# A change to a kernel

A Trainium2 kernel in Tile. Each change is traced through the code before it is run; then its result is given, and at the end why.

## The inputs

From the reference program:

~~~python
D_MODEL = 1024
BATCH = 1
SEQ = 256
DEPTH = 2
GRID_W = 64
CTX_LEN = 256
CHUNK = 128
Q_BLOCK = 128
NORM_EPS = 1e-6
ROPE_THETA = 10000.0
SSD_HEADS = 16
SSD_HEAD_DIM = 64
SSD_INNER = SSD_HEADS * SSD_HEAD_DIM
SSD_GROUPS = 2
SSD_STATE = 128
SSD_CONV = 3
SSD_CONV_CH = SSD_INNER + 2 * SSD_GROUPS * SSD_STATE
RET_HEADS = 4
RET_QK_DIM = 128
RET_V_DIM = 256
RET_QK = RET_HEADS * RET_QK_DIM
RET_INNER = RET_HEADS * RET_V_DIM
EVEN_IN = SSD_INNER + SSD_CONV_CH + 2 * SSD_HEADS + 2 * RET_QK + 2 * RET_INNER
EVEN_MIX = SSD_INNER + RET_INNER
DIFF_HEADS = 8
DIFF_HEAD_DIM = 64
DIFF_V_DIM = 2 * DIFF_HEAD_DIM
DIFF_INNER = DIFF_HEADS * DIFF_V_DIM
ODD_IN = 3 * DIFF_INNER
FFN_DENSE = 2816
N_EXPERTS = 8
TOP_K = 2
FFN_EXPERT = 3584
kernel_name = "hybrid_ssd_retention_diffattn_moe_dit"
~~~

The reference program's inputs, by name, type and shape:

~~~text
x: float32 [1, 256, 1024]
c: float32 [1, 1024]
ctx: float32 [1, 256, 1024]
c_ctx: float32 [1024]
even_w_mod: float32 [1, 1024, 6144]
even_b_mod: float32 [1, 6144]
even_norm1: float32 [1, 1024]
even_norm2: float32 [1, 1024]
even_w_in: float32 [1, 1024, 5664]
even_conv_w: float32 [1, 3, 1536]
even_conv_b: float32 [1, 1536]
even_dt_bias: float32 [1, 2, 16]
even_a_log: float32 [1, 2, 16]
even_d: float32 [1, 16]
even_ssd_norm: float32 [1, 1024]
even_ret_decay: float32 [1, 2, 4]
even_w_out: float32 [1, 2048, 1024]
even_ffn_gate: float32 [1, 1024, 2816]
even_ffn_up: float32 [1, 1024, 2816]
even_ffn_down: float32 [1, 2816, 1024]
odd_w_mod: float32 [1, 1024, 6144]
odd_b_mod: float32 [1, 6144]
odd_norm1: float32 [1, 1024]
odd_norm2: float32 [1, 1024]
odd_w_in: float32 [1, 1024, 3072]
odd_q_norm: float32 [1, 64]
odd_k_norm: float32 [1, 64]
odd_lambda: float32 [1, 4, 64]
odd_subln: float32 [1, 128]
odd_w_out: float32 [1, 1024, 1024]
odd_router: float32 [1, 1024, 8]
odd_exp_gate: float32 [1, 8, 1024, 3584]
odd_exp_up: float32 [1, 8, 1024, 3584]
odd_exp_down: float32 [1, 8, 3584, 1024]
~~~

## The kernel

This version passes the check below. Parts that the changes do not touch are left out, as marked.

~~~python
import math
from contextlib import ExitStack
import numpy as np
import concourse.bass as bass
import concourse.tile as tile
from concourse import mybir
from concourse._compat import with_exitstack
F32 = mybir.dt.float32
F32R = mybir.dt.float32r
BF16 = mybir.dt.bfloat16
I32 = mybir.dt.int32
AF = mybir.ActivationFunctionType
ALU = mybir.AluOpType
AX = mybir.AxisListType
PSUM = bass.MemoryType.PSUM
P = 128
D = 1024
KD = D // P
TT = 4
EPS = 1e-6
FFN = 2816
NE = 8
CAP = P
HALF = 64
ORDER = (0, 1, 7, 2, 6, 3, 5, 4)
SLOTS = (HALF,) + (CAP,) * 3 + (HALF,) * 4
FE = 3584
LAM_INIT = 0.8 - 0.6 * math.exp(-0.3)
C_ID, C_LE, C_GE, C_ONE, C_IO, C_FOLD, C_TIE = 0, 128, 256, 384, 512, 640, 672
Z_RF, Z_RB, Z_L1, Z_LB, Z_COS, Z_SIN, Z_CS = 0, 128, 256, 384, 512, 768, 1024
O_C, O_S, O_N = 0, 128, 256
ONE = ("q8", "msb", "m0", "m1", "s1", "s2", "s5")
# ... lines 33 to 61 left out
def _units(w, cols=512, ks=2):
    k, n = w.shape
    return np.ascontiguousarray(
        w.reshape(k // (ks * P), ks, P, n // cols, cols).transpose(3, 0, 2, 1, 4)
    ).reshape(n // cols, k // (ks * P), P, ks * cols)
def _cols(v):
    return np.ascontiguousarray(v.reshape(-1, P).T)
# ... lines 69 to 118 left out
class Net:
    def __init__(self, ctx, tc, a, out):
        self.tc, self.nc, self.a, self.out = tc, tc.nc, a, out
        pool = lambda n, b=1, **k: ctx.enter_context(tc.tile_pool(name=n, bufs=b, **k))
        self.pc = pool("con")
        self.pb = pool("big")
        self.pw = pool("wts")
        self.ps = pool("scr")
        self.pp = pool("psm", space=PSUM)
        self.pd = pool("spl", space=bass.MemoryType.DRAM)
    def big(self, slot, shape=(P, 4096), dt=F32, name=None):
        return self.pb.tile(list(shape), dt, name=name or f"big{slot}", tag=f"big{slot}")
    def scr(self, tag, shape=(P, 512), dt=F32, bufs=None):
        bufs = bufs or (1 if tag in ONE else 2)
        return self.ps.tile(list(shape), dt, name=tag, tag=tag, bufs=bufs)
    def mm(self, i):
        return self.pp.tile([P, 512], F32, name=f"mm{i}", tag=f"mm{i}", bufs=1)
    def acc(self):
        return self.pp.tile([P, 512], F32, name="acc", tag="acc", bufs=2)
    def tr(self):
        return self.pp.tile([P, 512], F32, name="tr", tag="tr", bufs=2)
    def rep(self, name, lo, n, parts=P):
        ap = self.a[name]
        return bass.AP(tensor=ap.tensor, offset=ap.offset + lo, ap=[[0, parts], [1, n]])
    def wraw(self, ap):
        t = self.pw.tile([P, 1024], F32, name="raw", tag="raw", bufs=5)
        self.loaded = self.nc.sync.dma_start(t, ap)
        return t
    def wsplit(self, raw):
        nc = self.nc
        hi = self.pw.tile([P, 1024], F32R, name="hi", tag="hi", bufs=3)
        lo = self.pw.tile([P, 1024], F32R, name="lo", tag="lo", bufs=3)
        nc.scalar.activation(hi, raw, AF.Copy)
        nc.vector.tensor_tensor(lo, raw, hi.bitcast(F32), op=ALU.subtract)
        return hi, lo
    def halves(self, ap):
        for u in range(ap.shape[0]):
            yield u, self.wraw(ap[u])
    def mm3(self, ps, lh, ll, rh, rl, first, last, skip=False):
        mm = self.nc.tensor.matmul
        mm(ps, lh, rh, start=first, stop=False, skip_group_check=skip)
        mm(ps, lh, rl, start=False, stop=False, skip_group_check=skip)
        mm(ps, ll, rh, start=False, stop=last, skip_group_check=skip)
# ... lines 162 to 164 left out
        def part(u, w, ts):
            for kk in range(2):
                hh, hl = h(2 * u + kk)
                c = slice(512 * kk, 512 * kk + 512)
                for t in ts:
                    if t not in ps:
                        ps[t] = self.mm(bank0 + list(toks).index(t))
                    s = slice(P * t, P * t + P)
                    self.mm3(ps[t], hh[:, s], hl[:, s], w[0][:, c], w[1][:, c], u + kk == 0, u == nu - 1 and kk == 1)
# ... lines 174 to 190 left out
        def part(u, w, s):
            for kk in range(2):
                hh, hl = h(2 * u + kk)
                for f in range(4):
                    if f not in ps:
                        ps[f] = self.mm(f)
                    c = slice(512 * kk + P * f, 512 * kk + P * f + P)
                    self.mm3(ps[f][:, s], w[0][:, c], w[1][:, c], hh[:, s], hl[:, s],
                             u + kk + s.start == 0, u == nu - 1 and kk == 1, lead > 0)
# ... lines 200 to 230 left out
    def mod_cols(self, ap, j):
        ap = ap[:, 0:2 * KD] if j < 4 else ap[:, 4 * j:4 * j + 4]
        ap = ap.rearrange("p (s k) r -> p s k r", s=2)
        return ap[:, :, 2 * j:2 * j + 2, :] if j < 4 else ap
    def mod_put(self, layer, j, src, n, lo=0):
        v = self.nc.vector
        mod, bias = self.mods[layer]
        dst = self.mod_cols(mod[:, :, lo:lo + n], j)
        v.tensor_reduce(dst, src, axis=AX.X, op=ALU.add)
        v.tensor_tensor(dst, dst, self.mod_cols(bias[:, :, None], j).to_broadcast([P, 2, 2, n]), op=ALU.add)
# ... lines 241 to 287 left out
    def row(self, layer, part, which, out):
        nc = self.nc
        mod = self.mods[layer][0]
        for j in range(2):
            pt = self.tr()
            for f in range(4):
                k = KD * part + 4 * j + f
                nc.tensor.transpose(pt[:, P * f:P * f + P], mod[:, k, which:which + 1].to_broadcast([P, P]), self.ident)
            nc.scalar.activation(out[:, 512 * j:512 * j + 512], pt, AF.Copy)
    def gates(self, layer, part, n=2):
        self.g = self.scr("q8", (P, 2, D))
        for i in range(n):
            self.row(layer, part, i, self.g[:, i, :])
# ... lines 301 to 314 left out
    def modulated(self, layer, part, x, norm, hh, hl, xn):
        nc = self.nc
        v = nc.vector
        A = self.pc.tile([P, KD, 2], F32, name="Acol", tag="Acol", bufs=2)
        mod = self.mods[layer][0]
        def rows(i):
            self.norm_rows([x[:, t, :] for t in (2 * i, 2 * i + 1)], [xn[:, t, :] for t in (2 * i, 2 * i + 1)])
# ... lines 322 to 340 left out
    def load_const(self, name, tag=None):
        t = self.pc.tile(list(self.a[name].shape), F32, name=name, tag=tag or name)
        self.nc.sync.dma_start(t, self.a[name])
        return t
    def start(self):
# ... lines 346 to 350 left out
        self.cond = self.pc.tile([P, KD, 32], F32, name="cond32")
# ... lines 352 to 358 left out
        self.mods = {n: (self.pc.tile([P, 48, 2], F32, name=n + "_mod"), self.load_const(n + "_bmod"))
# ... lines 360 to 375 left out
    def run(self):
        self.start()
        self.layer0()
        self.layer1()
        self.experts()
def weave(*gens):
    gens = [[g, n, 0] for g, n in gens]
    while gens:
        e = min(gens, key=lambda e: (e[2] + 0.5) / e[1])
        try:
            next(e[0])
            e[2] += 1
        except StopIteration:
            gens.remove(e)
def drain(*gens):
    for g in gens:
        for _ in g:
            pass
class Layer0(Net):
    def consts0(self):
# ... lines 396 to 399 left out
        self.small = self.pc.tile([P, 88], F32, name="small")
# ... lines 401 to 403 left out
        self.gl = self.pc.tile([P, 256], F32R, name="gl")
# ... lines 405 to 415 left out
    def layer0(self):
# ... lines 417 to 428 left out
        def copy_v(j):
            def f(t, ps):
                nc.scalar.activation(self.rv[:, t, 512 * j:512 * j + 512], ps, AF.Copy)
            return f
        def fill():
            yield from self.tok_block(unit(3), h, self.rope_q)
            yield from self.tok_block(unit(4), h, self.rope_k)
            for j in range(2):
                yield from self.tok_block(unit(5 + j), h, copy_v(j))
            yield from self.tok_block(unit(7), h, self.spill(0, 0))
            yield from self.tok_block(unit(8), h, self.spill(0, 1))
        def fill2():
            yield from self.tok_block(unit(9), h, self.spill(1, 0))
        self.zg = self.pd.tile([2, 2, TT, P, 512], F32, name="zg")
# ... lines 443 to 474 left out
        def gate_up(g):
            ah = self.big(slots[g][0], (P, KD, 512), F32R, "ah")
            al = self.big(slots[g][1], (P, KD, 512), F32R, "al")
            act[g] = (ah, al)
            for b in range(*groups[g]):
                yield from self.feat_block(a["ffn_gu"][b], h2, lead=0 if b else 3, evac=
                                           lambda ps, b=b: self.swiglu(ps, ah, al, 2 * (b - groups[g][0])))
        def down(g):
            ah, al = act[g]
            for j in range(2):
                yield from self.tok_block(a["ffn_d"][j, slice(*groups[g])], lambda k: (ah[:, k, :], al[:, k, :]),
                                          self.add_x(j), tail=3 * (g + j == 3))
        def ffn():
            yield from gate_up(0)
            self.gates("even", 5)
            yield from gate_up(1)
            yield from down(0)
            yield from gate_up(2)
            yield from down(1)
            self.last = down(2)
            for _ in range(3):
                yield next(self.last)
        weave((ffn(), 63), (self.adaln_v("odd", range(0, 12)), 52))
    def passage(self, block, before, rows, cols):
        for _ in range(before + 2):
            next(block)
        rows(0)
        next(block)
        for k in range(0, KD, 2):
            cols(k, 0)
        drain(block)
        rows(1)
        for k in range(0, KD, 2):
            cols(k, 1)
    def spill(self, i, j):
        nc = self.nc
        def f(t, ps):
            u = self.scr("s4", bufs=2)
            nc.scalar.activation(u, ps, AF.Copy)
            nc.sync.dma_start(self.zg[i, j, t], u)
        return f
    def gated(self, i, y):
        nc = self.nc
        for t in range(TT):
            for j in range(2):
                u = self.scr("s3")
                nc.sync.dma_start(u, self.zg[i, j, t])
                nc.scalar.activation(u, u, AF.Silu)
                w = y[:, t, 512 * j:512 * j + 512]
                nc.vector.tensor_tensor(w, w, u, op=ALU.mult)
    def swiglu(self, ps, ah, al, f0):
        nc = self.nc
        for i in range(2):
            sg = self.scr("s0")
            nc.scalar.activation(sg, ps[i], AF.Silu)
            t = self.scr("s3")
            nc.vector.tensor_tensor(t, sg, ps[2 + i], op=ALU.mult)
            nc.scalar.activation(ah[:, f0 + i, :], t, AF.Copy)
            nc.vector.tensor_tensor(al[:, f0 + i, :], t, ah[:, f0 + i, :].bitcast(F32), op=ALU.subtract)
    def add_x(self, j):
        nc = self.nc
        c = slice(512 * j, 512 * j + 512)
        def f(t, ps):
            u = self.scr("s3")
            nc.vector.tensor_tensor(u, ps, self.g[:, 0 if t >= 2 else 1, c], op=ALU.mult)
            nc.vector.tensor_tensor(self.x[:, t, c], self.x[:, t, c], u, op=ALU.add)
        return f
# ... lines 542 to 582 left out
    def dt_part(self, h):
# ... lines 584 to 602 left out
        N = TT * 32
        n3 = lambda ap: ap.rearrange("p (t c) -> p t c", c=32)
        bc = lambda lo: self.small[:, None, lo:lo + 32].to_broadcast([P, TT, 32])
        new = lambda n, dt=F32: pc.tile([P, N], dt, name=n)
# ... lines 607 to 620 left out
        ea = pc.tile([P, 32], F32, name="ea")
# ... lines 622 to 637 left out
        self.ex = pc.tile([P, 3 * N], F32, name="dt_ex")
# ... lines 639 to 734 left out
    def rope_q(self, t, ps):
        o = self.scr("s4")
        self.rope(ps, t, o)
        self.heads_T(t, o, self.qT)
    def rope_k(self, t, ps):
        o = self.rk[:, t, :]
        self.rope(ps, t, o)
        self.heads_T(t, o, self.kT)
    def heads_T(self, t, o, dst):
        nc = self.nc
        pt = self.tr()
        for h in range(4):
            nc.tensor.transpose(pt[:, P * h:P * h + P], o[:, P * h:P * h + P], self.ident)
        nc.scalar.activation(dst[:, :, P * t:P * t + P], pt.rearrange("p (h t) -> p h t", h=4), AF.Copy)
    def retention(self):
# ... lines 750 to 753 left out
        lam = pc.tile([P, 8], F32, name="rlam")
        nc.scalar.activation(lam, self.small[:, 80:88], AF.Exp)
        v.tensor_scalar(lam, lam, -1.0, None, op0=ALU.mult)
        tot = pc.tile([P, 8], F32, name="rtot")
        nc.scalar.activation(tot, lam, AF.Exp, scale=float(P))
        kf = pc.tile([P, 8], F32, name="rkf")
# ... lines 760 to 798 left out
                        nc.tensor.matmul(pt[:, 256 * j:256 * j + 256], kt[:, P * j:P * j + P],
                                         self.rv[:, c, 512 * hp + 256 * j:512 * hp + 256 * j + 256],
                                         start=True, stop=True)
                    new = hin[d][:, n, :]
                    if n:
                        o = 4 * d + 2 * hp
                        v.tensor_tensor(two(new), two(hin[d][:, n - 1, :]),
                                        tot[:, o:o + 2, None].to_broadcast([P, 2, 256]), op=ALU.mult)
                        v.tensor_tensor(new, new, pt, op=ALU.add)
                    else:
                        v.tensor_copy(new, pt)
                    before[d][order[d][n + 1]] = new
            yield
            for c in range(TT):
                cs = slice(P * c, P * c + P)
                pt = self.tr()
                for j in range(2):
                    nc.tensor.matmul(pt[:, P * j:P * j + P], self.kT[:, 2 * hp + j, cs], self.qT[:, 2 * hp + j, cs],
                                     start=True, stop=True)
                m = self.scr("m1", (P, 2, P))
                v.tensor_tensor(m, two(pt[:, 0:256]), dec, op=ALU.mult)
                py = self.acc()
                for j in range(2):
                    w = slice(256 * j, 256 * j + 256)
                    prod = [(m[:, j], self.rv[:, c, 512 * hp + 256 * j:512 * hp + 256 * j + 256])]
                    prod += [(qs[j, d][:, cs], before[d][c][:, w]) for d in range(2) if c in before[d]]
                    for i, (l, r) in enumerate(prod):
                        nc.tensor.matmul(py[:, w], l, r, start=i == 0, stop=i == len(prod) - 1)
                junk = self.scr("s5", (P, D), BF16)
                ss = self.scr("oss", (P, 2))
                rs = self.scr("ors", (P, 2))
                for j in range(2):
                    nc.scalar.activation(junk[:, 0:256], py[:, 256 * j:256 * j + 256], AF.Square,
                                         accum_out=ss[:, j:j + 1])
                self.rstd(rs, ss, 2, 1.0 / 256)
                v.tensor_tensor(two(self.rv[:, c, vs]), two(py), rs[:, :, None].to_broadcast([P, 2, 256]), op=ALU.mult)
                yield
class Layer1(Layer0):
    def layer1(self):
        nc, a = self.nc, self.a
        v = nc.vector
        n1 = self.load_const("odd_n1", "even_n1")
        odd = self.scr("m0", (P, O_N))
        nc.sync.dma_start(odd, a["odd"])
        gn = self.scr("m1", (P, 256))
        nc.sync.dma_start(gn, self.rep("qkn", 0, 256))
        knc = self.load_const("knc")
        sub = self.load_const("subln")
        self.tabs = self.pc.tile([P, 4, 128], F32, name="tabs", tag="zer")
        for i in range(4):
            lo = O_C if i % 2 == 0 else O_S
            v.tensor_tensor(self.tabs[:, i, :].rearrange("p (t c) -> p t c", t=2),
                            odd[:, lo:lo + 128].rearrange("p (t c) -> p t c", t=2),
                            gn[:, None, 64 * i:64 * i + 64].to_broadcast([P, 2, 64]), op=ALU.mult)
        v.tensor_scalar(self.tabs[:, 0:2, :], self.tabs[:, 0:2, :], 0.125, None, op0=ALU.mult)
        v.tensor_scalar(sub, sub, 1.0 - LAM_INIT, None, op0=ALU.mult)
        lt = self.scr("s1", (P, 256))
        nc.sync.dma_start(lt, self.rep("lam", 0, 256))
        l4 = lt.rearrange("p (a b c) -> p a b c", a=2, b=2)
        lp = self.scr("s2", (P, 2, 64))
        v.tensor_tensor(lp, l4[:, :, 0], l4[:, :, 1], op=ALU.mult)
        l2 = self.pc.tile([P, 2], F32, name="lam2")
        v.tensor_reduce(l2, lp, axis=AX.X, op=ALU.add)
        nc.scalar.activation(l2, l2, AF.Exp)
        self.lam = self.pc.tile([P, 1], F32, name="lam1")
        v.tensor_tensor(self.lam, l2[:, 0:1], l2[:, 1:2], op=ALU.subtract)
        v.tensor_scalar(self.lam, self.lam, -1.0, -LAM_INIT, op0=ALU.mult, op1=ALU.add)
        hh = self.big(2, (P, KD, 512), F32R, "hh1")
        hl = self.big(3, (P, KD, 512), F32R, "hl1")
        self.passage(self.last, 0, *self.modulated("odd", 0, self.x, n1, hh, hl, self.big(4, (P, TT, D), name="xn")))
        h = lambda k: (hh[:, k, :], hl[:, k, :])
        self.kT1 = self.big(0, (P, 8, 512), name="kT1")
        b1 = self.big(1, name="b1")
        self.qT1 = b1[:, 0:2048].rearrange("p (h t) -> p h t", h=8)
        self.o = b1[:, 2048:4096].rearrange("p (t c) -> p t c", t=2)
        self.v1 = self.big(5, (P, TT, D), name="v1")
        unit = lambda j: a["w_qkv"][j]
        stage = self.o.rearrange("p t c -> p (t c)").rearrange("p (n c) -> p n c", c=512)
        def staged(t, ps):
            nc.scalar.activation(stage[:, t], ps, AF.Copy)
            return stage[:, t]
        def k_evac(j):
            def f(t, ps):
                n = self.qk_norm(staged(t, ps), t - 2, 2)
                self.put_T(n, self.kT1[:, 4 * j:4 * j + 4, P * t:P * t + P], knc if t < 2 else None)
            return f
        def q_evac(j):
            def f(t, ps):
                n = self.qk_norm(staged(t, ps), t - 2, 0)
                self.put_T(n, self.qT1[:, 4 * j:4 * j + 4, P * t - 256:P * t - 128], None)
            return f
        def v_evac(j):
            def f(t, ps):
                nc.scalar.activation(self.v1[:, t, 512 * j:512 * j + 512], ps, AF.Copy)
            return f
        for j in range(2):
            drain(self.tok_block(unit(2 + j), h, k_evac(j), lead=3 * (j == 0)))
        for j in range(2):
            drain(self.tok_block(unit(j), h, q_evac(j), toks=(2, 3), bank0=2 * j))
        for j in range(2):
            drain(self.tok_block(unit(4 + j), h, v_evac(j)))
        self.gates("odd", 2, 1)
        self.sub = sub
        self.o_ss, self.o_eps = (self.pc.tile([P, 2, 2, 4], F32, name=n) for n in ("o_ss", "o_eps"))
        self.attention(range(0, 4))
        oh = self.oh = self.big(4, (P, 2, KD, 256), F32R, "oh")
        self.attended(0)
        self.experts_room()
        self.attention(range(4, 8))
        self.attended(1)
        ps = [self.mm(i) for i in range(4)]
        add = [self.add_x(j) for j in range(2)]
        for group in ([(u, j)] for u, j in ((0, 0), (0, 1), (1, 0), (1, 1), (2, 0))), [[(2, 1), (3, 0), (3, 1)]]:
            for pieces in group:
                w = {(u, j): self.wsplit(self.wraw(a["w_out1"][j, u])) for u, j in pieces}
                for t in range(2):
                    q = slice(P * t, P * t + P)
                    for u, j in pieces:
                        hi, lo = w[u, j]
                        for kk in range(2):
                            k = 2 * u + kk
                            c = slice(512 * kk, 512 * kk + 512)
                            self.mm3(ps[2 * t + j], oh[:, 0, k, q], oh[:, 1, k, q], hi[:, c], lo[:, c],
                                     k == 0, k == KD - 1)
        for t in range(2):
            for j in range(2):
                add[j](t + 2, ps[2 * t + j])
        weave((self.choose(0), 3), (self.choose(1), 3))
    def attended(self, i):
        nc = self.nc
        v = nc.vector
        hs = slice(4 * i, 4 * i + 4)
        rs = self.scr("ors", (P, 8))
        ss, ep = (ap[:, i].rearrange("p t h -> p (t h)") for ap in (self.o_ss, self.o_eps))
        self.rstd(rs, ss, 8, 1.0 / P, ep)
        for t in range(2):
            o = self.o[:, t, 512 * i:512 * i + 512].rearrange("p (h c) -> p h c", h=4)
            v.tensor_tensor(o, o, rs[:, 4 * t:4 * t + 4, None].to_broadcast([P, 4, P]), op=ALU.mult)
        for k in range(4 * i, 4 * i + 4, 2):
            pt = self.tr()
            for kk in range(2):
                for t in range(2):
                    c = 256 * kk + P * t
                    nc.tensor.transpose(pt[:, c:c + P], self.o[:, t, P * (k + kk):P * (k + kk) + P], self.ident)
            p3 = pt.rearrange("p (k s) -> p k s", k=2)
            k2 = slice(k, k + 2)
            nc.scalar.activation(self.oh[:, 0, k2, :], p3, AF.Copy, scale=self.sub)
            v.scalar_tensor_tensor(self.oh[:, 1, k2, :], p3, self.sub, self.oh[:, 0, k2, :].bitcast(F32),
                                   op0=ALU.mult, op1=ALU.subtract)
    def qk_norm(self, ps, lat, tab):
        nc = self.nc
        v = nc.vector
        g = lambda ap: ap.rearrange("p (h c) -> p h c", c=64)
        sq = self.scr("s0")
        nc.scalar.activation(sq, ps, AF.Square)
        ss = self.scr("oss", (P, 8))
        rs = self.scr("ors", (P, 8))
        v.tensor_reduce(ss, g(sq), axis=AX.X, op=ALU.add)
        self.rstd(rs, ss, 8, 1.0 / 64)
        n = self.scr("s3")
        v.tensor_tensor(g(n), g(ps), rs[:, :, None].to_broadcast([P, 8, 64]), op=ALU.mult)
        if lat >= 0:
            c, s = (self.tabs[:, tab + i, 64 * lat:64 * lat + 64] for i in range(2))
            u = self.scr("s4")
            u4, n4 = (ap.rearrange("p (h a b c) -> p h a b c", h=8, a=2, b=2) for ap in (u, n))
            s4 = s.rearrange("p (a b c) -> p a b c", a=2, b=2)
            for b in range(2):
                v.tensor_tensor(u4[:, :, :, b, :], n4[:, :, :, 1 - b, :],
                                s4[:, None, :, b, :].to_broadcast([P, 8, 2, 16]), op=ALU.mult)
            v.tensor_tensor(g(n), g(n), c[:, None, :].to_broadcast([P, 8, 64]), op=ALU.mult)
            v.tensor_tensor(n, n, u, op=ALU.add)
        return n
    def put_T(self, n, dst, scale):
        nc = self.nc
        pt = self.tr()
        for h in range(4):
            nc.tensor.transpose(pt[:, P * h:P * h + P], n[:, P * h:P * h + P], self.ident)
        p3 = pt.rearrange("p (h t) -> p h t", h=4)
        if scale is None:
            nc.scalar.activation(dst, p3, AF.Copy)
        else:
            nc.scalar.activation(dst, p3, AF.Copy, scale=scale)
    def attention(self, heads):
        nc = self.nc
        v = nc.vector
        for h in heads:
            for t in range(2):
                qs = slice(P * t, P * t + P)
                st = self.scr("ast", (P, 6))
                p = []
                for m in range(2):
                    r = slice(64 * m, 64 * m + 64)
                    ps = self.mm(2 * t + m)
                    nc.tensor.matmul(ps, self.qT1[r, h, qs], self.kT1[r, h, :], start=True, stop=True)
                    v.tensor_reduce(st[:, m:m + 1], ps, axis=AX.X, op=ALU.max, negate=True)
                    e = self.scr(f"s{3 * m}")
                    nc.scalar.activation(e, ps, AF.Exp, bias=st[:, m:m + 1], accum_out=st[:, 2 + m:3 + m])
                    p.append(e)
                v.reciprocal(st[:, 4:5], st[:, 3:4])
                v.scalar_tensor_tensor(st[:, 5:6], st[:, 2:3], self.lam, st[:, 4:5], op0=ALU.mult, op1=ALU.mult)
                v.scalar_tensor_tensor(p[0], p[1], st[:, 5:6], p[0], op0=ALU.mult, op1=ALU.add)
                v.scalar_tensor_tensor(self.o_eps[:, h // 4, t, h % 4:h % 4 + 1], st[:, 2:3], EPS, st[:, 2:3],
                                       op0=ALU.mult, op1=ALU.mult)
                pt = self.tr()
                for c in range(4):
                    nc.tensor.transpose(pt[:, P * c:P * c + P], p[0][:, P * c:P * c + P], self.ident)
                at = self.scr(f"s{1 + t}")
                nc.scalar.activation(at, pt, AF.Copy)
                po = self.acc()
                for c in range(4):
                    nc.tensor.matmul(po[:, 0:P], at[:, P * c:P * c + P], self.v1[:, c, P * h:P * h + P],
                                     start=c == 0, stop=c == 3)
                nc.scalar.activation(self.scr("s5", (P, D), BF16)[:, 0:P], po[:, 0:P], AF.Square,
                                     accum_out=self.o_ss[:, h // 4, t, h % 4:h % 4 + 1])
                nc.scalar.activation(self.o[:, t, P * h:P * h + P], po[:, 0:P], AF.Copy)
class Layer1Experts(Layer1):
    def experts_room(self):
        nc = self.nc
        v = nc.vector
        self.moe = self.x[:, 0:2, :]
        wr = self.load_const("router", "dt_u").rearrange("p (k e) -> p k e", e=NE)
        n2 = self.load_const("odd_n2", "even_n2")
        mod = self.mods["odd"][0]
        pc = self.acc()
        for k in range(KD):
            nc.tensor.matmul(pc[:, 0:NE], mod[:, 3 * KD + k, 0:1].to_broadcast([P, P]), wr[:, k, :],
                             start=k == 0, stop=k == KD - 1)
        new = lambda n, shape, tag=None: self.pc.tile([P] + shape, F32, name=n, tag=tag or n)
        self.wr0 = new("wr0", [NE])
        v.tensor_copy(self.wr0, pc[:, 0:NE])
        self.A2 = new("A2", [KD, 1])
        self.sh2 = mod[:, 3 * KD:4 * KD, 0:1]
        v.scalar_tensor_tensor(self.A2[:, :, 0], mod[:, 4 * KD:5 * KD, 0], 1.0, n2, op0=ALU.add, op1=ALU.mult)
        self.wr = new("wr", [KD, NE], "dt_d")
        v.tensor_tensor(self.wr, wr, self.A2.to_broadcast([P, KD, NE]), op=ALU.mult)
        self.sel, self.cw, self.rank = (new(n, [2, NE]) for n in ("sel", "cw", "rank"))
        self.rs2 = new("rs2", [2])
    def choose(self, t):
        nc = self.nc
        v = nc.vector
        x = self.x[:, 2 + t, :]
        ss = self.scr("nss", (P, 4))
        rs = self.rs2[:, t:t + 1]
        nc.scalar.activation(self.scr("s5", (P, D), BF16), x, AF.Square, accum_out=ss[:, 0:1])
        pl = self.acc()
        xT = [self.scr(f"m{i}") for i in range(2)]
        for i in range(2):
            pt = self.tr()
            for k in range(4):
                nc.tensor.transpose(pt[:, P * k:P * k + P], x[:, 512 * i + P * k:512 * i + P * k + P], self.ident)
            nc.scalar.activation(xT[i], pt, AF.Copy)
        for k in range(KD):
            nc.tensor.matmul(pl[:, 0:NE], xT[k // 4][:, P * (k % 4):P * (k % 4) + P], self.wr[:, k, :],
                             start=k == 0, stop=k == KD - 1)
        self.rstd(rs, ss[:, 0:1], 1, 1.0 / D)
        yield
        sel, cw = self.sel[:, t, :], self.cw[:, t, :]
        lg, ex, place = (self.scr(n, (P, NE)) for n in ("lg", "lx", "place"))
        v.scalar_tensor_tensor(lg, pl[:, 0:NE], rs, self.wr0, op0=ALU.mult, op1=ALU.add)
        cmp = self.scr("s3", (P, 2, NE, NE))
        mine, other = lg[:, :, None].to_broadcast([P, NE, NE]), lg[:, None, :].to_broadcast([P, NE, NE])
        v.tensor_tensor(cmp[:, 0], other, mine, op=ALU.is_equal)
        v.tensor_tensor(cmp[:, 1], other, mine, op=ALU.is_gt)
        v.tensor_tensor(cmp[:, 0], cmp[:, 0], self.con[:, C_TIE:C_TIE + NE * NE].rearrange("p (a b) -> p a b", b=NE),
                        op=ALU.mult)
        v.tensor_reduce(place, cmp.rearrange("p i a b -> p a i b"), axis=AX.XY, op=ALU.add)
        v.tensor_scalar(sel, place, 2.0, None, op0=ALU.is_lt)
        pr = self.acc()
        le, one = (self.con[:, c:c + P] for c in (C_LE, C_ONE))
        if t:
            nc.tensor.matmul(pr[:, 0:NE], one, self.sel[:, 0, :], start=True, stop=False)
        nc.tensor.matmul(pr[:, 0:NE], le, sel, start=not t, stop=True)
        self.ranked = v.tensor_tensor(self.rank[:, t, :], pr[:, 0:NE], sel, op=ALU.mult)
        yield
        m = self.scr("rmx", (P, 4))
        v.tensor_reduce(m[:, 0:1], lg, axis=AX.X, op=ALU.max, negate=True)
        nc.scalar.activation(ex, lg, AF.Exp, bias=m[:, 0:1])
        v.tensor_tensor(ex, ex, sel, op=ALU.mult)
        v.tensor_reduce(m[:, 1:2], ex, axis=AX.X, op=ALU.add)
        v.reciprocal(m[:, 2:3], m[:, 1:2])
        v.tensor_scalar(cw, ex, m[:, 2:3], None, op0=ALU.mult)
    def experts(self):
        nc = self.nc
        v = nc.vector
        self.nraw, self.wide, self.al_slot, self.rest_slot = -5, (2, 3, 0, 1), 4, 4
        self.place, self.eid, self.rooms = self.rank, [0] * NE, {}
        g = self.gather(0, 0)
        self.sorted()
        for i, n in enumerate(ORDER):
            if n:
                with self.tc.issue_after(self.loaded.ins):
                    self.eid[n] = nc.values_load(self.ids[0:1, n:n + 1], engines=[mybir.EngineType.SP],
                                                 min_val=0, max_val=NE - 1)
            nxt = ORDER[i + 1] if i + 1 < NE else None
            run = self.expert if SLOTS[n] == CAP else self.expert_half
            g = run(n, g, 0, nxt, not i, nxt is None)
        more = nc.values_load(self.more[0:1, 0:1], min_val=0, max_val=256)
        with self.tc.If(more > 0):
            self.nraw, self.wide, self.al_slot, self.rooms = 0, (3, 0, 1), 2, {}
            for t in range(2):
                v.memset(self.moe[:, t, :], 0.0)
            for n in range(NE):
                extra = nc.values_load(self.extra[0:1, n:n + 1], min_val=-P, max_val=256)
                with self.tc.If(extra > 0):
                    self.expert(n, self.gather(n, SLOTS[n]), SLOTS[n], None, False, False)
                if not n:
                    with self.tc.If(extra > P):
                        self.expert(n, self.gather(n, SLOTS[n] + P), SLOTS[n] + P, None, False, False)
            for t in range(2):
                for j in range(2):
                    c = slice(512 * j, 512 * j + 512)
                    u = self.scr("s3")
                    v.tensor_tensor(u, self.moe[:, t, c], self.rest[:, 2, c], op=ALU.mult)
                    self.put(t, c, u)
    def sorted(self):
        nc = self.nc
        v = nc.vector
        room = self.pc.tile([P, 384], F32, name="order", tag="dt_ex")
        at = [0]
        def new(shape):
            n = math.prod(shape)
            at[0] += n
            r = room[:, at[0] - n:at[0]]
            return r.rearrange("p (a b) -> p a b", b=shape[1]) if len(shape) == 2 else r
        e8 = lambda ap: ap[:, None, :].to_broadcast([P, NE, NE])
        io = self.con[:, C_IO:C_IO + NE]
        pn = self.tr()
        for t in range(2):
            nc.tensor.matmul(pn[:, 0:NE], self.con[:, C_ONE:C_ONE + P], self.sel[:, t, :], start=t == 0, stop=t == 1)
        cnt, key, pos = (new([NE]) for _ in range(3))
        v.tensor_copy(cnt, pn[:, 0:NE])
        v.tensor_copy(key, pn[:, 0:NE])
        v.tensor_scalar(key[:, 0:1], key[:, 0:1], 1024.0, None, op0=ALU.add)
        cmp = self.scr("s3", (P, 2, NE, NE))
        mine, other = key[:, :, None].to_broadcast([P, NE, NE]), e8(key)
        v.tensor_tensor(cmp[:, 0], other, mine, op=ALU.is_equal)
        v.tensor_tensor(cmp[:, 1], other, mine, op=ALU.is_gt)
        v.tensor_tensor(cmp[:, 0], cmp[:, 0], self.con[:, C_TIE:C_TIE + NE * NE].rearrange("p (a b) -> p a b", b=NE),
                        op=ALU.mult)
        v.tensor_reduce(pos, cmp.rearrange("p i a b -> p a i b"), axis=AX.XY, op=ALU.add)
        v.tensor_scalar(pos, pos, 1.0, None, op0=ALU.add)
        hot = new([NE, NE])
        v.tensor_tensor(hot, e8(pos), io[:, :, None].to_broadcast([P, NE, NE]), op=ALU.is_equal)
        self.place, self.wts = (new([2, NE]) for _ in range(2))
        num = new([2, NE])
        u = self.scr("s3", (P, 2, NE, NE))
        for src, dst in ((self.rank, self.place), (self.cw, self.wts)):
            v.tensor_tensor(u, src[:, :, None, :].to_broadcast([P, 2, NE, NE]),
                            hot[:, None].to_broadcast([P, 2, NE, NE]), op=ALU.mult)
            v.tensor_reduce(dst, u, axis=AX.X, op=ALU.add)
        v.tensor_tensor(u[:, 0], e8(io), hot, op=ALU.mult)
        v.tensor_tensor(u[:, 1], e8(cnt), hot, op=ALU.mult)
        v.tensor_reduce(num, u, axis=AX.X, op=ALU.add)
        v.tensor_scalar(num[:, 0], num[:, 0], -1.0, None, op0=ALU.add)
        self.ids = new([NE]).bitcast(I32)
        v.tensor_copy(self.ids, num[:, 0])
        for lo, hi, cap in ((0, 1, HALF), (1, 4, CAP), (4, NE, HALF)):
            v.tensor_scalar(num[:, 1, lo:hi], num[:, 1, lo:hi], -float(cap), None, op0=ALU.add)
        self.extra = new([NE]).bitcast(I32)
        v.tensor_copy(self.extra, num[:, 1])
        top = new([1])
        v.tensor_reduce(top, num[:, 1], axis=AX.X, op=ALU.max)
        v.tensor_scalar(top, top, 0.0, None, op0=ALU.max)
        self.more = new([1]).bitcast(I32)
        v.tensor_copy(self.more, top)
    def put(self, t, c, part):
        r = self.rest[:, t, c]
        self.nc.vector.tensor_tensor(r, r, part, op=ALU.add)
        self.nc.sync.dma_start(self.out[P * t:P * t + P, c], r)
    def gather(self, n, base):
        nc = self.nc
        v = nc.vector
        half = SLOTS[n] == HALF and not base
        w = HALF if half else P
        wts = self.cw if self.place is self.rank else self.wts
        p = self.scr("m0", (P, 2, P))
        io = self.con[:, None, C_IO:C_IO + w].to_broadcast([P, P // w, w])
        for t in range(2):
            r = self.place[:, t, n:n + 1]
            if base:
                rb = self.scr("grk", (P, 1))
                v.tensor_scalar(rb, r, -float(base), None, op0=ALU.add)
                r = rb
            v.tensor_scalar(p[:, t, :].rearrange("p (a b) -> p a b", b=w), io, r, None, op0=ALU.is_equal)
        pn = self.scr("s1", (P, 2, P))
        for t in range(2):
            nc.scalar.activation(pn[:, t, 0:w], p[:, t, 0:w], AF.Copy, scale=self.rs2[:, t:t + 1])
        xg = self.scr("q8", (P, KD, w)) if half else self.scr("q8", (P, 2, KD, P), F32R)
        per = 512 // w
        for k in range(0, KD, per):
            pt = self.tr()
            f = xg if half else self.scr("s4", (P, per, w))
            for kk in range(per):
                for t in range(2):
                    nc.tensor.matmul(pt[:, w * kk:w * kk + w],
                                     self.x[:, 2 + t, P * (k + kk):P * (k + kk) + P], pn[:, t, 0:w],
                                     start=t == 0, stop=t == 1)
            for kk in range(per):
                g, sc, b = pt[:, w * kk:w * kk + w], self.A2[:, k + kk], self.sh2[:, k + kk]
                if n or base or kk % 2:
                    nc.scalar.activation(f[:, kk], g, AF.Identity, scale=sc, bias=b)
                else:
                    v.tensor_scalar(f[:, kk], g, sc, b, op0=ALU.mult, op1=ALU.add)
            if not half:
                nc.scalar.activation(xg[:, 0, k:k + 4, :], f, AF.Copy)
                v.tensor_tensor(xg[:, 1, k:k + 4, :], f, xg[:, 0, k:k + 4, :].bitcast(F32), op=ALU.subtract)
        pt = self.tr()
        for t in range(2):
# ... lines 1207 to 1214 left out
    def raw2(self, ap):
# ... lines 1216 to 1228 left out
        return [t[:, i] for i in range(2)]
    def weights(self, name, n, *at):
        ap, e = self.a[name], self.eid[n]
        if isinstance(e, int):
            return ap[(e,) + at]
        return ap[(bass.ds(e, 1),) + at].rearrange("o p c -> (o p) c")
    def so_far(self, b):
        t, c = b // 2, slice(512 * (b % 2), 512 * (b % 2) + 512)
        r, pool = self.rest[:, t, c], self.nc.gpsimd
        pool.tensor_tensor(r, self.moe[:, t, c], self.rest[:, 2, c], op=ALU.mult)
        pool.tensor_tensor(r, r, self.x[:, 2 + t, c], op=ALU.add)
# ... lines 1240 to 1249 left out
        def turn(b, t):
            pt = self.tr()
            for f in range(2):
                nc.tensor.transpose(pt[:, P * f:P * f + P], t[:, P * f:P * f + P], self.ident)
            nc.scalar.activation(ap[:, 4 * b:4 * b + 4, :].rearrange("p (h f) s -> p f h s", h=2),
                                 pt[:, 0:256].rearrange("p (f h s) -> p f h s", f=2, h=2), AF.Copy)
# ... lines 1256 to 1278 left out
        py = self.acc()
# ... lines 1280 to 1331 left out
        py = [self.acc(), self.acc()]
# ... lines 1333 to 1359 left out
def body(ctx, tc, a, out):
    Layer1Experts(ctx, tc, a, out).run()
def kernel(**inputs):
    import concourse.bacc as _bacc
    from concourse.bass_utils import run_bass_kernel_spmd as _run
    nc = _bacc.Bacc("TRN2", target_bir_lowering=False, num_devices=1)
    arrays = _layout(inputs)
    a = {n: nc.dram_tensor(n, v.shape, mybir.dt.from_np(v.dtype), kind="ExternalInput").ap() for n, v in arrays.items()}
    out = nc.dram_tensor("out_0_dram", (256, D), F32, kind="ExternalOutput").ap()
    with tile.TileContext(nc) as tc:
        body(tc, a, out)
    r = _run(nc, [arrays], core_ids=[0])
    return r.results[0]["out_0_dram"].reshape(1, 256, D)
~~~

## The check

Each version is built for the chip and then run in the instruction-level simulator with its race detector on. The run must end, and the outputs must be finite and agree with the reference within bounds. A version can fail by a data race, a semaphore race, a deadlock, NaN or inf, wrong values, a read of memory that it has not written, or a refusal by the build. The simulator fills memory that was never written with NaN and refuses most reads of bytes that still belong to an earlier tile. Tile gives a tile its slot at its first write; tiles of one tag take their slots in the order in which the code first writes them, while other ready work may be reordered; a deadlock over slots is found when the kernel is built.

## Change 1, to the kernel above

~~~diff
--- before.py
+++ after.py
@@ -996,14 +996,14 @@
                     p.append(e)
                 v.reciprocal(st[:, 4:5], st[:, 3:4])
                 v.scalar_tensor_tensor(st[:, 5:6], st[:, 2:3], self.lam, st[:, 4:5], op0=ALU.mult, op1=ALU.mult)
-                v.scalar_tensor_tensor(p[0], p[1], st[:, 5:6], p[0], op0=ALU.mult, op1=ALU.add)
+                nc.gpsimd.scalar_tensor_tensor(p[0], p[1], st[:, 5:6], p[0], op0=ALU.mult, op1=ALU.add)
                 v.scalar_tensor_tensor(self.o_eps[:, h // 4, t, h % 4:h % 4 + 1], st[:, 2:3], EPS, st[:, 2:3],
                                        op0=ALU.mult, op1=ALU.mult)
                 pt = self.tr()
                 for c in range(4):
                     nc.tensor.transpose(pt[:, P * c:P * c + P], p[0][:, P * c:P * c + P], self.ident)
                 at = self.scr(f"s{1 + t}")
-                nc.scalar.activation(at, pt, AF.Copy)
+                v.tensor_copy(at, pt)
                 po = self.acc()
                 for c in range(4):
                     nc.tensor.matmul(po[:, 0:P], at[:, P * c:P * c + P], self.v1[:, c, P * h:P * h + P],
~~~

### Trace

1. The diff, hunk by hunk.
 - Hunk line 1: in `attention`, the combine `p[0] = p[1]*st[:,5:6] + p[0]` moves from `v` to `nc.gpsimd`. Buffers: `p[0]` (tag s0, bufs 2), `p[1]` (tag s3, bufs 2), `st` (tag ast, bufs 2), all [128, ...] F32 in SBUF.
 - Hunk line 2: the evacuation of `pt` (PSUM tag tr, bufs 2) into `at` (tag s1 for t=0, s2 for t=1, bufs 1 each, since both are in `ONE`) moves from ScalarE `activation(..., AF.Copy)` to `v.tensor_copy`. No shape, tag or index changes.

2. Memory reach of the GpSimd operation. `e = self.scr(f"s{3 * m}")` gives tags s0 and s3 from `self.ps`, the pool opened as `pool("scr")` with no space argument, so SBUF. `st = self.scr("ast", (P, 6))` is in the same pool. The output is `p[0]`, SBUF. The Trainium skill's PSUM page says GpSimd cannot touch PSUM; no operand here is PSUM, so that rule is not met.

3. Is the instruction itself available on GpSimd? The printed code has `pool.tensor_tensor(r, self.moe[:, t, c], ...)` in `so_far` on `nc.gpsimd`, which shows two-input tensor work there. No printed line uses `scalar_tensor_tensor` on that engine. The Trainium skill does not say whether GpSimd takes that form; its GPSIMD page names `tensor_tensor`, `iota`, `memset`, `tensor_copy` as examples and calls the engine flexible. This point stays open as a build risk, not a finding.

4. Operand shapes. `p[0]`, `p[1]`: [128, 512], F32, both starting at partition 0. `st[:, 5:6]`: [128, 1] F32, a per-partition scalar. mult then add give p1*s + p0, as before. In-place output equals in1 element for element, so each element is read before its own write. Each Q7 core works on its 16 partitions, and the scalar is in the same partition, so no core reads another core's partitions.

5. Ordering of the moved combine, head 0, t=0. Writers: the two Exp activations (ScalarE) write p[0], p[1] and `st[:, 2:3]`, `st[:, 3:4]`; VectorE writes `st[:, 4:5]` and `st[:, 5:6]`. GpSimd reads st[:,5:6], p[0], p[1]. Question: was the VectorE-to-combine order formerly given only by sharing an engine? Tile records a dependency for each tile access and generates semaphores, so the RAW on `st` becomes a cross-engine wait. The next VectorE line writes `self.o_eps` and reads `st[:, 2:3]`; it shares only a read of `st`. The transposes read `p[0][:, P*c:...]` after GpSimd's write, another tracked RAW. Ordered.

6. Slot reuse. Tag s0 has two slots: iteration (h=0,t=0) slot A, (0,1) slot B, (1,0) slot A again. The third Exp waits on the release of the first p[0], which depends on its transposes; those depend on GpSimd's combine. GpSimd waits only on iteration-0 work. Tag s3 is released after the combine. `ast` likewise: third use waits for combine 0. No wait points forward, for heads 0 to 3 and the middle and last trips (h=7, t=1). No cycle.

7. Evacuation. `v.tensor_copy(at, pt)`: PSUM read of [128, 512] F32, one bank, into SBUF [128, 512] F32. One PSUM input, which VectorE allows. The transposes fill columns 0 to 511, so every byte read is written. The skill's PSUM page warns of collisions when two engines touch one bank and quadrant; `pt` is written by TensorE then read by VectorE under the RAW wait, and the next `tr()` writer of that slot waits for the release. `po` is in `acc`, another tile and so another bank.

8. Slot order on VectorE: t=0 uses s1, t=1 uses s2, one buffer each. The copy at h=1,t=0 waits for the four matmuls of h=0,t=0 reading `at`. Those need `at` (done), `self.v1`, and an `acc` slot; with two `acc` slots, from the third `po` on that needs an earlier `po` read by ScalarE's Square and Copy. These in turn sit behind ScalarE work of earlier or near iterations. Could VectorE's copy block a reduce that ScalarE needs for that release? The scheduler places an instruction when its slot is free, and tile order per tag is unchanged, so the dependency graph stays acyclic.

9. Values. A Copy of F32 to F32 is the same on VectorE: the engine computes in FP32. The combine's rounding on GpSimd may differ by last bits; `o_eps` is unaffected, being from `st[:, 2:3]`. `po` feeds a normalised output, and then `choose`, where a near-tie in routing could flip only on a tiny gap. The VectorE write of `at` is F32, as read by the F32 matmul with `self.v1`.

10. GpSimd against other work: the shared port pair with VectorE only blocks for time. No DMA on the GpSimd queue appears in this function.

11. Weighing. No data path, slot or bank fault was found. The riskiest access is GpSimd's in-place combine on `p[0]`, closed by the tracked transposes reading `p[0][:, P * c:P * c + P]`. The one unsettled point is whether the build accepts `scalar_tensor_tensor` on GpSimd; a refusal would come before any run. The forecast is a pass, with the build as the main alternative.

Verdict before the run: it passes the check (chance of passing: 72 in 100).

### Result

The version was refused by the build.

~~~text
ValueError: I-8180: Engine Pool is invalid for TensorScalarPtr instruction. Must be DVE. A scalar_tensor_tensor runs only on the Vector engine (DVE), and the compiler refuses the program. Use nc.vector.scalar_tensor_tensor
  line 1361, in body: Layer1Experts(ctx, tc, a, out).run()
  line 379, in run: self.layer1()
  line 903, in layer1: self.attention(range(0, 4))
  line 999, in attention: nc.gpsimd.scalar_tensor_tensor(p[0], p[1], st[:, 5:6], p[0], op0=ALU.mult, op1=ALU.add)
~~~

## Trying a fix

The build refuses with I-8180: the engine Pool is invalid for a TensorScalarPtr instruction, and a scalar_tensor_tensor runs only on the Vector engine. Line 999, in attention, is the combine that the change moved to nc.gpsimd; line 903 is the first call, attention(range(0, 4)). Step 3 left this open as a build risk and did not settle it. The moved evacuation, v.tensor_copy(at, pt), is not named. A repair that keeps this move has to do p[0] + p[1] * st[:, 5:6] on GpSimd in instructions that the engine takes. so_far already does a multiply and an add there with tensor_tensor, so the scalar can enter as a broadcast operand. Every other printed scalar_tensor_tensor is issued on v and needs no change.

~~~diff
--- before.py
+++ after.py
@@ -997,5 +997,6 @@
                 v.reciprocal(st[:, 4:5], st[:, 3:4])
                 v.scalar_tensor_tensor(st[:, 5:6], st[:, 2:3], self.lam, st[:, 4:5], op0=ALU.mult, op1=ALU.mult)
-                nc.gpsimd.scalar_tensor_tensor(p[0], p[1], st[:, 5:6], p[0], op0=ALU.mult, op1=ALU.add)
+                nc.gpsimd.tensor_tensor(p[1], p[1], st[:, 5:6].to_broadcast([P, 512]), op=ALU.mult)
+                nc.gpsimd.tensor_tensor(p[0], p[0], p[1], op=ALU.add)
                 v.scalar_tensor_tensor(self.o_eps[:, h // 4, t, h % 4:h % 4 + 1], st[:, 2:3], EPS, st[:, 2:3],
                                        op0=ALU.mult, op1=ALU.mult)
~~~

Both new lines are tensor_tensor, the form so_far issues on GpSimd, with all operands in SBUF, so the refused instruction is gone. The product goes back into p[1], which nothing else reads, so no tile or space is added. Both lines start at partition 0, so each Q7 core reads only its own partitions. What remains is whether the build takes the zero-step scalar operand on this engine, and a last-bit difference in routing; both seem small. Chance of passing: 90 in 100.

The patched version passed the check.

The run confirms that the build takes both GpSimd tensor_tensor lines, the broadcast of `st[:, 5:6]` included, and that the outputs stay within bounds; it was not run on a chip. The patch cures the fault for the check and keeps both moves of the change. It gives up the fused form: two instructions replace one, and `p[1]` is overwritten. No other printed line needs mending.

## Why change 1 failed

The deciding rule is one of engine choice: the fused scalar-and-tensor form has one legal engine, the Vector engine. It comes from the build's message. Operand shapes, memory spaces and ordering play no part in it. Before the change the combine stood on `v`, that is `nc.vector`, the engine that the rule demands, and nothing else protected it.

On a chip. The build refuses this version, so no program exists and nothing reaches a chip.

The trace in hindsight. Step 3 went wrong in its weight, not its direction. It asked the right question and then wrote "This point stays open as a build risk, not a finding", and step 11 forecast a pass over it. It leaned on `pool.tensor_tensor` in `so_far`, which shows one form on GpSimd and says nothing of a fused scalar-and-tensor form.

Every printed `scalar_tensor_tensor` of the passing kernel, in `attended`, `attention`, `experts_room` and `choose`, is on `v`, while the only printed compute on GpSimd is plain `tensor_tensor`. The Trainium skill's VectorE page also names `scalar_tensor_tensor` among the instructions whose SBUF inputs the compiler back end compares. That pattern is evidence against the move, though short of the rule itself.

Step 8 closes its slot question on an asserted acyclic graph rather than a line; the patched version keeps that copy and passes.

To carry over. A `scalar_tensor_tensor` runs only on the Vector engine, so a change that issues one on any other engine is refused by the build. A `tensor_tensor` on GpSimd elsewhere in the kernel does not show that GpSimd takes the fused form.
